# A change to a kernel

A Trainium2 kernel in Tile. Each change is traced through the code before it is run; then its result is given, and at the end why.

## The reference

~~~python
import numpy as np
def setup_inputs():
    B, N = 8, 2176
    return {
        "a": np.random.randn(B, N, N).astype(np.float32),
        "b": np.random.randn(B, N, N).astype(np.float32),
    }
def reference(a, b):
    prod = np.matmul(a, b)
    traces = np.diagonal(prod, axis1=1, axis2=2).sum(axis=-1)
    return traces.astype(np.float32)
import numpy as _np_drawn
_drawn = setup_inputs
def setup_inputs():
    _np_drawn.random.seed(228853995)
    return _drawn()
~~~

## The kernel

This version passes the check below.

~~~python
from contextlib import ExitStack
import concourse.bass as bass
import concourse.tile as tile
from concourse import mybir
from concourse._compat import with_exitstack
class Counted:
    def __init__(self, nc, name):
        self.sem, self.count = nc.alloc_semaphore(name), 0
    def by(self, ins, n=1):
        ins.then_inc(self.sem, n)
        self.count += n
        return self.count
@with_exitstack
def kernel_body(
    ctx: ExitStack,
    tc: tile.TileContext,
    a: bass.AP,
    b: bass.AP,
    out: bass.AP,
):
    nc = tc.nc
    P = 128
    BATCH, N, N2 = a.shape
    assert N == N2 and N % P == 0
    NT = N // P
    SIX, FIVE = 6, 5
    TWICE = 2 * SIX
    assert TWICE + FIVE == NT
    LAST = BATCH - 1
    A_FIVE, A_SIXES = 0, (FIVE * P, FIVE * P + SIX * P)
    CUT = A_SIXES[1]
    bf16 = mybir.dt.bfloat16
    f32 = mybir.dt.float32
    MUL, ADD = mybir.AluOpType.mult, mybir.AluOpType.add
    SLOTS, PRODUCTS = 3, 3
    HALF = 9 * P
    const = ctx.enter_context(tc.tile_pool(name="const", bufs=1))
    big = ctx.enter_context(tc.tile_pool(name="big", bufs=1))
    psum = ctx.enter_context(tc.tile_pool(name="psum", bufs=1, space=bass.MemoryType.PSUM))
    at = big.tile([P, NT, N], bf16, tag="at")
    a_six = big.tile([P, SIX, N], bf16, tag="a_six")
    a_five = big.tile([P, FIVE, N], bf16, tag="a_five")
    b_six = big.tile([P, TWICE, N], bf16, tag="b_six")
    b_five = big.tile([P, FIVE, N], bf16, tag="b_five")
    identity32 = const.tile([P, P], f32, tag="identity32")
    identity16 = const.tile([P, P], bf16, tag="identity16")
    ones = const.tile([P, 1], f32, tag="ones")
    sums = const.tile([P, PRODUCTS * LAST], f32, tag="sums")
    late = const.tile([P, 16], f32, tag="late")
    diagonal = const.tile([P, P], bf16, tag="diagonal")
    result = const.tile([P, BATCH], f32, tag="result")
    slots = [psum.tile([P, 8, P], f32, tag=f"aT{k}", name=f"aT{k}") for k in range(SLOTS)]
    trace_ps = psum.tile([P, P], f32, tag="trace")
    total = psum.tile([1, PRODUCTS * LAST + 16], f32, tag="total")
    groups = [(0, SIX), (SIX * P, SIX), (TWICE * P, FIVE)]
    def tiles_of(rows, start, m):
        words = rows.bitcast(f32)
        dst = at[:, :, start:start + P * m].rearrange("q v (p r) -> q v p r", r=m)
        pairs, singles = [], []
        for first, bm in groups:
            v = first // P
            if bm % 2 == 0:
                for t in range(bm // 2):
                    pairs.append((v + 2 * t, first // 2 + t, bm // 2))
            else:
                singles += [(v + r, first + r, bm) for r in range(bm)]
        for v, c0, step in pairs:
            yield (
                [(f32, r, words[:, r, c0:c0 + step * (P - 1) + 1:step]) for r in range(m)],
                dst[:, v:v + 2, :, :],
                lambda ps: ps[:, 0:m, :].bitcast(bf16).rearrange("q r (p s) -> q s p r", s=2),
            )
        each = 16 // m
        for at0 in range(0, len(singles), each):
            some = singles[at0:at0 + each]
            yield (
                [
                    (bf16, n * m + r, rows[:, r, c0:c0 + step * (P - 1) + 1:step])
                    for n, (_, c0, step) in enumerate(some) for r in range(m)
                ],
                dst[:, some[0][0]:some[0][0] + len(some), :, :],
                lambda ps, k=len(some): ps.bitcast(bf16).rearrange("q a b -> q (a b)")[
                    :, 0:k * m * P
                ].rearrange("q (n r p) -> q n p r", r=m, p=P),
            )
    five_tiles = list(tiles_of(a_five, A_FIVE, FIVE))
    six_tiles = [list(tiles_of(a_six, start, SIX)) for start in A_SIXES]
    tiles = five_tiles + six_tiles[0] + six_tiles[1]
    EACH, HEAD = len(tiles), len(five_tiles)
    SECOND = HEAD + len(six_tiles[0])
    assert len(six_tiles[0]) % SLOTS == 0
    on_vector = [n for n in range(EACH) if n % 4 == 3]
    on_scalar = [n for n in range(EACH) if n % 4 != 3]
    def flat(t):
        return t.rearrange("p r k -> p (r k)")
    def six(src):
        return src[0:TWICE * P, :].rearrange("(g p r) k -> p g (r k)", g=2, r=SIX)
    def rows_of(src, start, m, r0, r1):
        return src[start:start + P * m, :].rearrange("(p r) k -> p (r k)", r=m)[:, r0 * N:r1 * N]
    by_twos = "p (g r) k -> p g (r k)"
    def last_b(v):
        if v < TWICE:
            return b_six[:, v, :]
        return b_five[:, v - TWICE, :]
    class Piece:
        def __init__(self, v0, v1, lo=0, hi=N, parts=((0, P),)):
            self.v0, self.v1, self.lo, self.hi, self.parts = v0, v1, lo, hi, parts
            t, base = (b_six, 0) if v0 < TWICE else (b_five, TWICE)
            start, m = next((s, m) for s, m in groups if s <= v0 * P < s + m * P)
            r0, r1 = v0 - start // P, v1 - start // P
            assert r1 <= m and (v1 - v0 == 1 or (lo, hi) == (0, N))
            self.dst = flat(t[:, v0 - base:v1 - base, :])[:, lo:hi + (v1 - v0 - 1) * N]
            src = b[LAST, start:start + P * m, :].rearrange("(p r) k -> p (r k)", r=m)
            self.src = src[:, r0 * N + lo:(r1 - 1) * N + hi]
    pieces = [
        Piece(0, 3), Piece(3, 5), Piece(5, 6), Piece(6, 9), Piece(9, 12), Piece(12, 14),
        Piece(14, 15), Piece(15, 16),
        Piece(16, 17, 4 * P, N), Piece(16, 17, P, 4 * P), Piece(16, 17, 0, P),
    ]
    BEFORE, LEAVE = 2, 8
    shares = [
        (0, 0, 3, 0, CUT), (1, 3, 5, 0, CUT), (2, 5, 6, 0, CUT), (2, 0, 6, CUT, N),
        (3, 6, 9, 0, N), (4, 9, 11, 0, N), (6, 14, 15, 0, N), (7, 15, 16, HALF, N),
        (8, 16, 17, 4 * P, 8 * P),
    ]
    def on_vector_engine(v, c):
        return any(v0 <= v < v1 and lo <= c < hi for _, v0, v1, lo, hi in shares)
    words, middle = flat(b_six[:, 0:2, :].bitcast(f32)), N // 2
    nc.scalar.dma_start(out=words, in_=rows_of(a[0], A_FIVE, FIVE, 0, 1))
    nc.scalar.copy(out=a_five[:, 0, :middle], in_=words[:, :middle])
    nc.vector.tensor_copy(out=a_five[:, 0, middle:], in_=words[:, middle:])
    with tc.tile_critical(no_gpsimd_drain=True) as section:
        def counted(name):
            return Counted(nc, name)
        d_a6, d_a5, d_b6, d_b5 = (counted(f"load_{x}") for x in ("a6", "a5", "b6", "b5"))
        d_late = [counted(f"late{n}") for n in range(len(pieces))]
        zeros, ready = counted("zeros"), counted("ready")
        moved, made = nc.alloc_semaphore("moved"), nc.alloc_semaphore("made")
        free = [nc.alloc_semaphore(f"free{k}") for k in range(SLOTS)]
        scalar_done, vector_done = counted("scalar_done"), counted("vector_done")
        product, early, added = counted("product"), counted("early"), counted("added")
        parts, summed, resulted = counted("parts"), counted("summed"), counted("resulted")
        stored, idle = counted("stored"), nc.alloc_semaphore("idle")
        class Stay:
            def __init__(self, which):
                self.which, self.eng = which, nc.engines[which]
                self.regs = nc.alloc_registers(f"stay_{which.name}", engines=(which,))
                nc.regs_mov(self.regs, 0)
                self.head = f"stay_{which.name}_head"
                self.eng.br(self.head)
                nc.switch_bb(self.head)
            def mark(self):
                self.at = self.eng.mark_branch_hint_location()
            def end(self):
                after = f"stay_{self.which.name}_after"
                self.eng.br_lt(self.regs, 0, on_true=self.head, on_false=after).branch_hint(self.at)
                nc.switch_bb(after)
        gp = nc.gpsimd
        gp_stays = Stay(mybir.EngineType.Pool)
        gp_stays.mark()
        arrivals = []
        def fetch(count, dst, src, opens=False):
            reached = count.by(gp.dma_start(out=dst, in_=src), 16)
            if opens:
                arrivals.append((count.sem, reached))
        def fetch_six(n, g):
            fetch(d_a6, flat(a_six), rows_of(a[n], A_SIXES[g], SIX, 0, SIX), True)
        def fetch_pieces(some):
            for k in some:
                fetch(d_late[k], pieces[k].dst, pieces[k].src)
        for n in range(BATCH):
            r0 = 0 if n else 1
            fetch(d_a5, flat(a_five[:, r0:, :]), rows_of(a[n], A_FIVE, FIVE, r0, FIVE), True)
            if n:
                gp.wait_ge(made, EACH * n)
            fetch_six(n, 0)
            if n == 0:
                tc.wait_critical_data_deps()
                gp.wait_ge(zeros.sem, 2)
                for t in (identity32, identity16):
                    ready.by(gp.affine_select(
                        out=t, in_=t, compare_op=mybir.AluOpType.not_equal, fill=1.0, base=0,
                        pattern=[[-1, P]], channel_multiplier=1,
                    ))
            else:
                gp.wait_ge(product.sem, PRODUCTS * n - 1)
            if n < LAST:
                fetch(d_b6, b_six.rearrange(by_twos, g=2), six(b[n]))
            else:
                fetch_pieces(range(BEFORE))
            gp.wait_ge(made, EACH * n + SECOND)
            fetch_six(n, 1)
            if n:
                gp.wait_ge(product.sem, PRODUCTS * n)
            if n < LAST:
                fetch(d_b5, flat(b_five), rows_of(b[n], TWICE * P, FIVE, 0, FIVE))
            else:
                fetch_pieces(range(BEFORE, len(pieces)))
        for _ in range(20):
            gp.sem_inc(idle)
        gp.drain()
        sp = nc.sync
        for sem, reached in arrivals:
            sp.wait_ge(sem, reached)
            sp.sem_inc(moved, 1)
        pe = nc.tensor
        class Loop:
            def __init__(self, name, turns):
                self.name, self.turns = name, turns
                self.regs = nc.alloc_registers(name, engines=(mybir.EngineType.PE,))
                nc.regs_mov(self.regs, 0)
                pe.br(f"{name}_head")
                nc.switch_bb(f"{name}_head")
            def mark(self):
                self.at = pe.mark_branch_hint_location()
            def end(self):
                nc.regs_alu(self.regs, self.regs, 1, op=ADD)
                pe.br_lt(
                    self.regs, self.turns, on_true=f"{self.name}_head", on_false=f"{self.name}_end",
                ).branch_hint(self.at)
                nc.switch_bb(f"{self.name}_end")
        def transposes(some, base):
            pe.wait_ge(moved, 1).then_inc(moved, -1)
            uses = [0] * SLOTS
            for n, (moves, _, _) in enumerate(some):
                k = (base + n) % SLOTS
                uses[k] += 1
                pe.wait_ge(free[k], uses[k])
                for dtype, place, src in moves:
                    if dtype == f32:
                        last = pe.transpose(slots[k][:, place, :], src, identity32)
                    else:
                        ps16 = slots[k].bitcast(bf16).rearrange("q a b -> q (a b)")
                        last = pe.transpose(ps16[:, place * P:(place + 1) * P], src, identity16)
                last.then_inc(made, 1)
            for k in range(SLOTS):
                pe.sem_inc(free[k], -uses[k])
        pe.wait_ge(ready.sem, 3)
        for k in range(SLOTS):
            pe.sem_inc(free[k])
        pe_stays = Stay(mybir.EngineType.PE)
        batches = Loop("batches", BATCH)
        transposes(five_tiles, 0)
        halves = Loop("halves", 2)
        halves.mark()
        transposes(six_tiles[0], HEAD)
        halves.end()
        batches.mark()
        batches.end()
        pe_stays.mark()
        pe.wait_ge(product.sem, PRODUCTS * LAST)
        early.by(pe.matmul(total[:, 0:PRODUCTS * LAST], ones, sums, start=True, stop=True))
        pe.wait_ge(scalar_done.sem, BATCH)
        pe.wait_ge(vector_done.sem, BATCH)
        work = []
        for k, piece in enumerate(pieces):
            for v in range(piece.v0, piece.v1):
                row = last_b(v)
                for c in range(piece.lo, piece.hi, P):
                    if not on_vector_engine(v, c):
                        work.append((k, at[:, v, c:c + P], row[:, c:c + P]))
        waited = -1
        for w, (k, x, y) in enumerate(work):
            if k != waited:
                if k == LEAVE:
                    pe.wait_ge(parts.sem, len(shares) - 1)
                    pe_stays.end()
                pe.wait_ge(d_late[k].sem, d_late[k].count)
                waited = k
            ins = pe.matmul(trace_ps, x, y, start=w == 0, stop=w == len(work) - 1)
        added.by(ins)
        act = nc.scalar
        act_stays = Stay(mybir.EngineType.Activation)
        act_stays.mark()
        for n in range(BATCH):
            for t in on_scalar:
                _, dst, view = tiles[t]
                if t == on_scalar[0] and n:
                    act.wait_ge(product.sem, PRODUCTS * n)
                act.wait_ge(made, EACH * n + t + 1)
                ins = act.copy(out=dst, in_=view(slots[t % SLOTS]))
                if t != on_scalar[-1]:
                    ins.then_inc(free[t % SLOTS], 1)
                else:
                    scalar_done.by(ins)
        dve = nc.vector
        dve_stays = Stay(mybir.EngineType.DVE)
        dve_stays.mark()
        ready.by(dve.memset(ones, 1.0))
        for t in (identity32, identity16):
            zeros.by(dve.memset(t, 0.0))
        def multiply_reduce(x, y, acc, out=None):
            return dve.tensor_tensor_reduce(
                out=x if out is None else out, in0=x, in1=y, scale=1.0, scalar=0.0,
                op0=MUL, op1=ADD, accum_out=acc,
            )
        def copies(n, some):
            for t in some:
                _, dst, view = tiles[t]
                if t == on_vector[0] and n:
                    dve.wait_ge(product.sem, PRODUCTS * n)
                dve.wait_ge(made, EACH * n + t + 1)
                ins = dve.tensor_copy(out=dst, in_=view(slots[t % SLOTS]))
                if t != on_vector[-1]:
                    ins.then_inc(free[t % SLOTS], 1)
                else:
                    vector_done.by(ins)
        def late_part(cols):
            k, v0, v1, lo, hi = shares[cols]
            dve.wait_ge(d_late[k].sem, d_late[k].count)
            if v1 - v0 > 1:
                x, y = at[:, v0:v1, lo:hi], b_six[:, v0:v1, lo:hi]
            else:
                x, y = at[:, v0, lo:hi], last_b(v0)[:, lo:hi]
            parts.by(multiply_reduce(x, y, late[:, cols:cols + 1]))
        first = [t for t in on_vector if t < SECOND]
        second = [t for t in on_vector if t >= SECOND]
        for n in range(LAST):
            def product_of(k, load, x, y):
                dve.wait_ge(load.sem, 16 * (n + 1))
                at_col = PRODUCTS * n + k
                product.by(multiply_reduce(x, y, sums[:, at_col:at_col + 1]))
            copies(n, first)
            dve.wait_ge(made, EACH * n + SECOND)
            product_of(0, d_b6, at[:, 0:TWICE, 0:CUT], b_six[:, :, 0:CUT])
            copies(n, second)
            dve.wait_ge(vector_done.sem, n + 1).then_inc(free[on_vector[-1] % SLOTS], 1)
            dve.wait_ge(scalar_done.sem, n + 1).then_inc(free[on_scalar[-1] % SLOTS], 1)
            product_of(1, d_b6, at[:, 0:TWICE, CUT:N], b_six[:, :, CUT:N])
            product_of(2, d_b5, flat(at[:, TWICE:NT, :]), flat(b_five))
        copies(LAST, first)
        dve.wait_ge(made, EACH * LAST + SECOND)
        late_part(0)
        late_part(1)
        copies(LAST, second[:1])
        late_part(2)
        copies(LAST, second[1:])
        dve.wait_ge(made, EACH * BATCH)
        for cols in range(3, 6):
            late_part(cols)
        dve.wait_ge(early.sem, 1)
        dve.reduce_sum(
            out=result[:1, 0:LAST],
            in_=total[:, 0:PRODUCTS * LAST].rearrange("o (b n) -> o b n", n=PRODUCTS),
            axis=mybir.AxisListType.X,
        )
        dve.wait_ge(scalar_done.sem, BATCH)
        for cols in range(6, len(shares)):
            late_part(cols)
        cols = len(shares)
        dve.wait_ge(added.sem, 1)
        parts.by(multiply_reduce(identity32, trace_ps, late[:, cols:cols + 1], out=diagonal))
        cols += 1
        pe.wait_ge(parts.sem, cols)
        summed.by(pe.matmul(
            total[:, PRODUCTS * LAST:PRODUCTS * LAST + cols], ones, late[:, :cols], start=True, stop=True,
        ))
        dve.wait_ge(summed.sem, 1)
        resulted.by(dve.reduce_sum(
            out=result[:1, LAST:], in_=total[:, PRODUCTS * LAST:PRODUCTS * LAST + cols],
            axis=mybir.AxisListType.X,
        ))
        dve_stays.end()
        act.wait_ge(resulted.sem, 1)
        stored.by(act.dma_start(
            out=out.rearrange("(a b) -> a b", a=1), in_=result[:1, :],
        ), 16)
        act_stays.end()
        gp.wait_ge(resulted.sem, 1)
        gp_stays.end()
    landed = gp.to_reg(16)
    awaited = gp.wait_ge(stored.sem, landed).then_inc(stored.sem, 1)
    tc.add_manual_dep(
        awaited.ins, section.name,
        mybir.DependencyInfo(mybir.DependencyClass.NoSync, mybir.DependencyReason.DATA),
    )
_INS = ['a', 'b']
_OUTS = [((8,), 'float32')]
def kernel(**inputs):
    import numpy as _np
    import concourse.bacc as _bacc
    import concourse.tile as _tile
    from concourse import mybir as _mybir
    from concourse.bass_utils import run_bass_kernel_spmd as _run
    nc = _bacc.Bacc("TRN2", target_bir_lowering=False, num_devices=1)
    arrays, args = {}, []
    for name in _INS:
        a = _np.ascontiguousarray(inputs[name])
        if a.dtype.kind in "iu":
            a = a.astype(_np.int64)
        arrays[f"in_{name}_dram"] = a
        args.append(nc.dram_tensor(f"in_{name}_dram", a.shape, _mybir.dt.from_np(a.dtype), kind="ExternalInput").ap())
    for i, (shape, dtype) in enumerate(_OUTS):
        dt = _mybir.dt.from_np(_np.dtype(dtype))
        args.append(nc.dram_tensor(f"out_{i}_dram", shape, dt, kind="ExternalOutput").ap())
    with _tile.TileContext(nc) as tc:
        kernel_body(tc, *args)
    r = _run(nc, [arrays], core_ids=[0])
    got = tuple(r.results[0][f"out_{i}_dram"] for i in range(len(_OUTS)))
    return got[0]
~~~

## The check

Each version is built for the chip and then run in the instruction-level simulator with its race detector on. The run must end, and the outputs must be finite and agree with the reference within bounds. A version can fail by a data race, a semaphore race, a deadlock, NaN or inf, wrong values, a read of memory that it has not written, or a refusal by the build. The simulator fills memory that was never written with NaN and refuses most reads of bytes that still belong to an earlier tile. Tile gives a tile its slot at its first write; tiles of one tag take their slots in the order in which the code first writes them, while other ready work may be reordered; a deadlock over slots is found when the kernel is built.

## Change 1, to the kernel above

~~~diff
--- before.py
+++ after.py
@@ -33,7 +33,6 @@
     f32 = mybir.dt.float32
     MUL, ADD = mybir.AluOpType.mult, mybir.AluOpType.add
     SLOTS, PRODUCTS = 3, 3
-    HALF = 9 * P
     const = ctx.enter_context(tc.tile_pool(name="const", bufs=1))
     big = ctx.enter_context(tc.tile_pool(name="big", bufs=1))
     psum = ctx.enter_context(tc.tile_pool(name="psum", bufs=1, space=bass.MemoryType.PSUM))
@@ -91,6 +90,8 @@
     assert len(six_tiles[0]) % SLOTS == 0
     on_vector = [n for n in range(EACH) if n % 4 == 3]
     on_scalar = [n for n in range(EACH) if n % 4 != 3]
+    last_on_vector = [n for n in on_vector if n < SECOND] + [SECOND + j for j in (1, 4, 7)]
+    last_on_scalar = [n for n in range(EACH) if n not in last_on_vector]
     def flat(t):
         return t.rearrange("p r k -> p (r k)")
     def six(src):
@@ -120,8 +121,7 @@
     BEFORE, LEAVE = 2, 8
     shares = [
         (0, 0, 3, 0, CUT), (1, 3, 5, 0, CUT), (2, 5, 6, 0, CUT), (2, 0, 6, CUT, N),
-        (3, 6, 9, 0, N), (4, 9, 11, 0, N), (6, 14, 15, 0, N), (7, 15, 16, HALF, N),
-        (8, 16, 17, 4 * P, 8 * P),
+        (3, 6, 9, 0, N), (4, 9, 11, 0, N), (6, 14, 15, 0, N), (8, 16, 17, 4 * P, 8 * P),
     ]
     def on_vector_engine(v, c):
         return any(v0 <= v < v1 and lo <= c < hi for _, v0, v1, lo, hi in shares)
@@ -140,6 +140,7 @@
         scalar_done, vector_done = counted("scalar_done"), counted("vector_done")
         product, early, added = counted("product"), counted("early"), counted("added")
         parts, summed, resulted = counted("parts"), counted("summed"), counted("resulted")
+        passed = counted("passed")
         stored, idle = counted("stored"), nc.alloc_semaphore("idle")
         class Stay:
             def __init__(self, which):
@@ -236,8 +237,6 @@
             for k in range(SLOTS):
                 pe.sem_inc(free[k], -uses[k])
         pe.wait_ge(ready.sem, 3)
-        for k in range(SLOTS):
-            pe.sem_inc(free[k])
         pe_stays = Stay(mybir.EngineType.PE)
         batches = Loop("batches", BATCH)
         transposes(five_tiles, 0)
@@ -263,7 +262,7 @@
         for w, (k, x, y) in enumerate(work):
             if k != waited:
                 if k == LEAVE:
-                    pe.wait_ge(parts.sem, len(shares) - 1)
+                    pe.wait_ge(passed.sem, 1)
                     pe_stays.end()
                 pe.wait_ge(d_late[k].sem, d_late[k].count)
                 waited = k
@@ -273,19 +272,24 @@
         act_stays = Stay(mybir.EngineType.Activation)
         act_stays.mark()
         for n in range(BATCH):
-            for t in on_scalar:
+            mine = last_on_scalar if n == LAST else on_scalar
+            for t in mine:
                 _, dst, view = tiles[t]
-                if t == on_scalar[0] and n:
+                if t == mine[0] and n:
                     act.wait_ge(product.sem, PRODUCTS * n)
                 act.wait_ge(made, EACH * n + t + 1)
                 ins = act.copy(out=dst, in_=view(slots[t % SLOTS]))
-                if t != on_scalar[-1]:
+                if t != mine[-1]:
                     ins.then_inc(free[t % SLOTS], 1)
                 else:
                     scalar_done.by(ins)
+        act.wait_ge(d_late[LEAVE - 1].sem, d_late[LEAVE - 1].count)
+        passed.by(act.copy(out=a_five[:, 0, 0:1856], in_=a_five[:, 1, 0:1856]))
         dve = nc.vector
         dve_stays = Stay(mybir.EngineType.DVE)
         dve_stays.mark()
+        for k in range(SLOTS):
+            dve.sem_inc(free[k])
         ready.by(dve.memset(ones, 1.0))
         for t in (identity32, identity16):
             zeros.by(dve.memset(t, 0.0))
@@ -294,14 +298,14 @@
                 out=x if out is None else out, in0=x, in1=y, scale=1.0, scalar=0.0,
                 op0=MUL, op1=ADD, accum_out=acc,
             )
-        def copies(n, some):
+        def copies(n, some, final):
             for t in some:
                 _, dst, view = tiles[t]
                 if t == on_vector[0] and n:
                     dve.wait_ge(product.sem, PRODUCTS * n)
                 dve.wait_ge(made, EACH * n + t + 1)
                 ins = dve.tensor_copy(out=dst, in_=view(slots[t % SLOTS]))
-                if t != on_vector[-1]:
+                if t != final:
                     ins.then_inc(free[t % SLOTS], 1)
                 else:
                     vector_done.by(ins)
@@ -320,21 +324,22 @@
                 dve.wait_ge(load.sem, 16 * (n + 1))
                 at_col = PRODUCTS * n + k
                 product.by(multiply_reduce(x, y, sums[:, at_col:at_col + 1]))
-            copies(n, first)
+            copies(n, first, on_vector[-1])
             dve.wait_ge(made, EACH * n + SECOND)
             product_of(0, d_b6, at[:, 0:TWICE, 0:CUT], b_six[:, :, 0:CUT])
-            copies(n, second)
+            copies(n, second, on_vector[-1])
             dve.wait_ge(vector_done.sem, n + 1).then_inc(free[on_vector[-1] % SLOTS], 1)
             dve.wait_ge(scalar_done.sem, n + 1).then_inc(free[on_scalar[-1] % SLOTS], 1)
             product_of(1, d_b6, at[:, 0:TWICE, CUT:N], b_six[:, :, CUT:N])
             product_of(2, d_b5, flat(at[:, TWICE:NT, :]), flat(b_five))
-        copies(LAST, first)
+        copies(LAST, first, last_on_vector[-1])
         dve.wait_ge(made, EACH * LAST + SECOND)
         late_part(0)
         late_part(1)
-        copies(LAST, second[:1])
+        second = last_on_vector[len(first):]
+        copies(LAST, second[:1], second[-1])
         late_part(2)
-        copies(LAST, second[1:])
+        copies(LAST, second[1:], second[-1])
         dve.wait_ge(made, EACH * BATCH)
         for cols in range(3, 6):
             late_part(cols)
~~~

### Trace

1. The diff, hunk by hunk.
- `HALF` removed; its only use was the share `(7, 15, 16, HALF, N)`.
- New lists `last_on_vector`, `last_on_scalar`: the split of tiles in batch `LAST`; touches `slots`, `free`, `made`.
- `shares` goes from 9 to 8 entries; touches `late`, `parts`, `work`.
- New semaphore `passed`.
- The three opening `sem_inc(free[k])` leave PE.
- PE at `k == LEAVE` waits on `passed` in place of `parts`.
- ACT loop uses `mine`; after it a wait on `d_late[7]` and a copy inside `a_five` that raises `passed`.
- DVE issues the three `sem_inc(free[k])` before its memsets.
- `copies` takes `final`.
- Last batch: `second` is rebuilt from `last_on_vector`.

2. Tile counts. Groups of 6, 6, 5 give 6 pairs and 5 singles. For m = 5, `each` = 3, so 6 + 2 = 8 tiles; for m = 6, `each` = 2, so 6 + 3 = 9. HEAD = 8, SECOND = 17, EACH = 26. `on_vector` = 3, 7, 11, 15, 19, 23. `last_on_vector` = 3, 7, 11, 15, 18, 21, 24. `last_on_scalar` from 17 on is 17, 19, 20, 22, 23, 25. The tiles from 17 on all write `at` columns CUT = 1408 to 2176: tiles 17 to 22 write v pairs (0,1) to (10,11), tile 23 writes v 12-13, tile 24 v 14-15, tile 25 v 16.

3. Opening increments. Could PE wait on `free[k]` before the seed, or the seed mix with a copy's increment? PE starts after `pe.wait_ge(ready.sem, 3)`, and `ready` counts the DVE memset of `ones`, which stands after the three `dve.sem_inc`. The two `affine_select` increments also follow `gp.wait_ge(zeros.sem, 2)`, again later DVE instructions. Every copy's increment follows `made`, hence PE's start. The seed is ordered ahead of all of it.

4. `free` in the last batch. Slot is t % 3. Five tiles: slots 0,1,2 used 3,3,2 times. Each half: 3,3,3, with base 8 matching t % 3 for both 8..16 and 17..25. At tile 17 each `free[k]` holds one credit once tiles 14, 15, 16 are copied. Slot 2: tile 17 waits for 1, tile 20 for 2 (copy 17, ACT), tile 23 for 3 (copy 20, ACT). Slot 0: tile 18 for 1, tile 21 for 2 (copy 18, DVE), tile 24 for 3 (copy 21, DVE). Slot 1: tile 19 for 1, tile 22 for 2 (copy 19), tile 25 for 3 (copy 22). The withheld increments belong to tile 24 (`vector_done`) and tile 25 (`scalar_done`), the last users of slots 0 and 1. No wait lacks its count, and each value has one source. Batches 0 to 6 pass `on_vector[-1]` = 23 and `mine[-1]` = 25, the values the two `then_inc(free[...])` lines after `copies(n, second, ...)` refer to.

5. Cycle check on DVE. `late_part(0)`, `(1)` need pieces 0 and 1, fetched before `gp.wait_ge(made, EACH * n + SECOND)`. Copy 18 needs `made` 182 + 19, reachable with slots freed by 14, 15. `late_part(2)` needs piece 2, issued after `fetch_six(7, 1)` and `product` 21, with no dependence on tiles 21 or 24. Progress holds.

6. What `made` implies for readers of `at`. After `dve.wait_ge(made, EACH * BATCH)` (208), tile 25 is transposed, so PE passed the `free` waits of tiles 23, 24, 25: copies 20, 21, 22 and all earlier ones are complete. Open are copy 23 (now ACT), 24 (now DVE), 25 (ACT). Shares 3, 4, 5 read v 0-5, 6-8 and 9-10, all written by tiles up to 22. Does a share before `dve.wait_ge(scalar_done.sem, BATCH)` read v 12-13? None does; tile 23 is read only by PE, behind both `scalar_done` and `vector_done` at 8.

7. Share 6, `(6, 14, 15, 0, N)`. It reads and overwrites `at[:, 14, 0:N]`. Columns 1408 to 2176 are written by tile 24. In the passing code 24 % 4 = 0 put that copy on ACT, and `dve.wait_ge(scalar_done.sem, BATCH)` closed it. Now tile 24 is `second[-1]`, a `dve.tensor_copy` that raises `vector_done`. Which DVE wait follows that completion? In the last batch DVE waits on `made` 208 (covers only copies to 22), `d_late[2,3,4,6]` (DMAs hanging on `made` 199 and `product` 21), `early` (PE matmul behind `product` 21; the `vector_done` wait comes after it), and `scalar_done` 8 (copy 25, behind `made` 208). PE reaches tile 25 through `free[1]`, not through copy 24. `dve.wait_ge(vector_done.sem, n + 1)` exists only in the loop `range(LAST)`. No semaphore chain leads from copy 24 to `late_part(6)`.

8. Is queue order enough? The Trainium skill, "VectorE: DVE Perf Modes", states that the drain after a DVE instruction does not make a same-engine read after write safe, and that the compiler treats it as needing a semaphore. It also records that one intervening DVE instruction removed the stale read in measurement, and four stand between here (shares 3, 4, 5 and the `reduce_sum`). That is timing, not a completion signal. The code is inside `tc.tile_critical`, with hand-written waits, and elsewhere it orders its own DVE copies by semaphore: `vector_done` before `product_of(1, ...)`, `made` at SECOND for tiles 3 to 11. The write of v 14 by copy 24 and its read in share 6 form an unordered pair on every schedule.

9. Removed share. Row 15 is now wholly in `work`: piece 7, read by PE after `d_late[7]` and both done counts. `late` columns 0 to 7 are written by shares, column 8 by the diagonal; `cols` = 9, `parts` reaches 9, `total` columns 21 to 30 fit in 37. Coverage of the trace stays complete.

10. The ACT copy in `a_five`. It reads row 1, writes row 0, SBUF bf16, 1856 ≤ 2176, disjoint ranges. The DMA of `a_five` for batch 7 precedes `moved` and `made`; PE's reads of `a_five` end at `made` 190, and ACT has waited for 208. Nothing reads row 0 later. `d_late[7].count` is 16 when traced. `passed` has one increment and one wait.

11. Dropped wait `parts ≥ 8`. Did it guard PE data? PE matmuls for pieces 8 to 10 read v 16 columns outside 512 to 1024, while share 7 writes only `at[:, 16, 512:1024]`. `trace_ps` is read by DVE only after `added`. The ranges are disjoint, so the wait paced PE and nothing more.

12. Weighing. Semaphore counts close, no cycle appears, values are covered and the new operands are legal. One fault remains: moving tile 24 to DVE removes the `scalar_done` cover of `at[:, 14, 1408:2176]`, and no `vector_done` wait replaces it before `late_part(6)`. The numbers would probably come out right, given the intervening instructions, but the race detector is expected to report the pair. The forecast is a data race in SBUF in the last batch, with a pass as the alternative if intervening instructions count as order.

Verdict before the run: it fails with a data race (chance of passing: 30 in 100).

### Result

The version failed with a data race.

~~~text
RaceCondition: Single-core race (core 0)
READ(at_64) without proper synchronization with prior op WRITE(at_64) which is DVE instruction #101, but this READ is only synchronized with DVE instructions through #100.
Prior Instruction I-1010 : DVE TensorCopy wait:S[made]>=207 out=[dt.bfloat16@at_64_set+31872:[[36992, 128], [2176, 2], [1, 768]]] in=[dt.bfloat16@aT0_76_set:[[2048, 128], [768, 2], [1, 128], [128, 6]]]  update:S[vector_done]++1
Current Instruction I-1022 : DVE TENSOR_TENSOR_REDUCE wait:S[late6]>=16 out=[dt.bfloat16@at_64_set+30464:[[36992, 128], [1, 2176]], dt.float32@late_73_set+6:[[16, 128], [1, 1]]] in=[dt.bfloat16@at_64_set+30464:[[36992, 128], [1, 2176]], dt.bfloat16@b_five_68_set+4352:[[10880, 128], [1, 2176]], 0, 1] isa_opcode=174 verify=True op_name=TENSOR_TENSOR_REDUCE rd1_en=True subdim=0 shape=CustomDveShape.TTSS imm2=0.0 row=1 perf_max=0 stateful=False 
~~~

## Trying a fix

Step 7 found this fault. I-1010, DVE instruction #101 waiting for `made` 207, is copy 24; I-1022, waiting for `late6`, is `late_part(6)`, synchronized only through #100. It must wait for `vector_done` 8 beside its `scalar_done` wait, leaving the new tile split intact.

~~~diff
--- before.py
+++ after.py
@@ -350,4 +350,5 @@
             axis=mybir.AxisListType.X,
         )
+        dve.wait_ge(vector_done.sem, BATCH)
         dve.wait_ge(scalar_done.sem, BATCH)
         for cols in range(6, len(shares)):
~~~

`vector_done` rises once per batch, and its eighth increment is copy 24's own, so reaching 8 proves the write of row 14 complete before `late_part(6)`. The copy precedes the wait and needs nothing after it, so no cycle arises. Shares 3 to 5 touch other rows, and PE already waits for both done counts. The remaining risk is a fault hidden behind this one, around `passed` or the moved seeds of `free`; their orders appear closed. Chance of passing: 90 in 100.

The patched version passed the check.

The run confirms that waiting for `vector_done` at `BATCH` closes the reported pair and that no second fault was hidden behind it; the patched version was not run on a chip. The line cures the fault with one wait on the copy's own count and gives up no part of the change. The last share reads only columns 512 to 1023 of row 16, written by tile 7 (DVE) and tile 16 (ACT). The earlier wait for `made` 208 covers both copies, so no other place needs mending.

## Why change 1 failed

The deciding rule comes from the message: a DVE read must be synchronized with an earlier DVE write, and queue order does not count. Before the change tile 24 was in `on_scalar`, so the `scalar_done` wait protected share 6.

The measurement cited in step 8, where one intervening DVE instruction removed the stale read, gets no credit from the checker. Four intervene here, so likely only the checker objects; not run on a chip.

The trace in hindsight. Step 7 decided it and holds: it followed tile 24 from ACT to DVE, went through the DVE waits before `late_part(6)` and found none behind the copy's completion.

The result settles the doubt of steps 8 and 12: the race detector does not count the four intervening DVE instructions as order. The patched version keeps the moved `free` seeds, the `a_five` copy and the dropped `parts` wait, and it passes, so the conclusions of steps 3, 4, 10 and 11 stand in the simulator. The remark in step 12 that the numbers would probably come out right was a guess, not run on the failing version.

To carry over. When a copy moves to another engine in hand-synchronized code, list each later reader of its output and check that a wait ordered behind the moved copy's completion (or, for a reader on the same engine, a wait or an explicit drain) precedes it. The wait may be on the copy's own count, or on another count that can be reached only after it, as `made` 208 is for the copies up to tile 22. This includes readers on the same engine as the moved copy.
